# A change to a kernel

A Trainium2 kernel in Tile. Each change is traced through the code before it is run; then its result is given, and at the end why.

## The inputs

From the reference program:

~~~python
D_MODEL = 1024
BATCH = 1
SEQ = 1024
DEPTH = 1
GRID_W = 64
HEAD_DIM = 64
D_MIX = D_MODEL
A_HEADS = 8
A_KV_HEADS = 2
B_HEADS = 8
A_WIDTH = A_HEADS * HEAD_DIM
A_KV_WIDTH = A_KV_HEADS * HEAD_DIM
B_WIDTH = B_HEADS * HEAD_DIM
SPLITS = (A_WIDTH, A_KV_WIDTH, A_KV_WIDTH, A_WIDTH, B_WIDTH, B_WIDTH, B_WIDTH, B_WIDTH)
D_IN = sum(SPLITS)
Q_BLOCK = 128
AXIS_DIM = HEAD_DIM // 2
ROPE_PAIRS = AXIS_DIM // 2
ROPE_THETA = 10000.0
NA_KH = 8
NA_KW = 16
NA_COL_BLOCK = 16
NA_BAND = NA_COL_BLOCK + NA_KW
EPS = 1e-6
kernel_name = "hymba_gqa_axialrope_natten_encoder"
_drawn_inputs = setup_inputs
def setup_inputs(seed: int = 0) -> dict:
    key = jax.random.key(seed)
    ks = jax.random.split(key, 9)
    x = jax.random.normal(ks[0], (BATCH, SEQ, D_MODEL), jnp.float32)
    norm_gain = 1.0 + 0.02 * jax.random.normal(ks[1], (DEPTH, D_MODEL), jnp.float32)
    w_in = jax.random.normal(ks[2], (DEPTH, D_MODEL, D_IN), jnp.float32) * D_MODEL ** -0.5
    q_norm_a = 1.0 + 0.02 * jax.random.normal(ks[3], (DEPTH, HEAD_DIM), jnp.float32)
    k_norm_a = 1.0 + 0.02 * jax.random.normal(ks[4], (DEPTH, HEAD_DIM), jnp.float32)
    na_rpb = 0.02 * jax.random.normal(ks[5], (DEPTH, B_HEADS, 2 * NA_KH - 1, 2 * NA_KW - 1), jnp.float32)
    w_out = jax.random.normal(ks[6], (DEPTH, D_MIX, D_MODEL), jnp.float32) * D_MIX ** -0.5
    final_norm_gain = 1.0 + 0.02 * jax.random.normal(ks[7], (D_MODEL,), jnp.float32)
    return {"x": x, "norm_gain": norm_gain, "w_in": w_in, "q_norm_a": q_norm_a,
            "k_norm_a": k_norm_a, "na_rpb": na_rpb, "w_out": w_out,
            "final_norm_gain": final_norm_gain}
def setup_inputs(seed=0):
    import zlib
    import numpy as np
    out = dict(_drawn_inputs(seed))
    spreads = {}
    factors = {'norm_gain': 8.0,
     'q_norm_a': 8.0,
     'k_norm_a': 8.0,
     'na_rpb': 34.614,
     'final_norm_gain': 8.194}
    for name, (base, spread) in spreads.items():
        noise = np.random.default_rng([zlib.crc32(name.encode()), seed]).standard_normal(out[name].shape)
        drawn = base * np.exp(spread * noise) if base else spread * noise
        out[name] = __import__('jax').numpy.asarray(drawn.astype(out[name].dtype))
    for name, factor in factors.items():
        out[name] = (out[name] * factor).astype(out[name].dtype)
    return out
~~~

## The kernel

This version passes the check below. Parts that the changes do not touch are left out, as marked.

~~~python
from contextlib import ExitStack
import numpy as np
import concourse.bass as bass
import concourse.tile as tile
from concourse import mybir
from concourse._compat import with_exitstack
F32 = mybir.dt.float32
F16 = mybir.dt.float16
BF16 = mybir.dt.bfloat16
AF = mybir.ActivationFunctionType
OP = mybir.AluOpType
AX = mybir.AxisListType
PSUM = bass.MemoryType.PSUM
P = 128
KC = 8
NU = 8
GC = 256
NH = 8
D = 64
NX = 4
BASE_A, BASE_B = (1.72, 2.6, 2.8), (1.7, 1.6, 2.0)
HAND = 6
SKEW_A, SKEW_B, LATER = 5, 4, 17
FILL_A = [(4, 5.0), (7, 4.2)]
FILL_A_END = 3.6
CHUNKS_A = 264
FILL_B = []
# ... lines 28 to 34 stand in the diff
AREA, MIX = 34816, 51328
RING, VB1 = 5, 24576
SLOTS = {"both": (16384, 2048, 4), "qc": (24576, 2048, 2), "stg1": (28672, 2048, 3), "stg": (18432, 2048, 3),
         "t": (0, 3072, 3), "ptb": (9216, 3072, 3), "th": (32896, 2048, 1), "y": (32896, 2048, 1),
         "p32": (AREA + 14464, 3072, 1)}
ORDER = (0, 7, 1, 2, 3, 4, 5, 6)
KVA, QA, QB, KB, VB, GATE, GB = 0, 1, 3, 5, 7, 9, 11
ROW0 = [min(max(r - 4, 0), 8) for r in range(16)]
class Flow:
    def __init__(self):
        self.slot = 0
        self.due = {}
# ... lines 47 to 49 left out
        self.base = None
# ... lines 51 to 54 left out
    def at(self, delay, pos, fn, *a):
        self.due.setdefault((self.slot + delay, pos), []).append((fn, a))
    def job(self, eng, cost, fn, *a, delay=1, late=1, key=None):
        self.jobs.append((late, self.slot + delay, self.number(), eng, cost, fn, a, key, self.tail))
# ... lines 59 to 74 left out
    def work(self, eng, early=None, more=False):
# ... lines 76 to 79 left out
        while True:
            due = [j for j in self.jobs if j[3] == eng and j[1] <= self.slot]
            kept = sum(j[4] for j in due if j[0] == 0 and j[8] == self.slot)
            due = sorted((j for j in due if j[0] == 0 or j[4] / 2 < self.left[eng] - kept),
                         key=lambda j: (j[8] == self.slot, *j[:3]))
# ... lines 85 to 90 left out
    def run(self, pos):
        for fn, a in self.due.pop((self.slot, pos), []):
            fn(*a)
    def add(self, *gens):
        self.queue += gens
    def fill(self, n):
        self.credit += n
        while self.credit >= 1.0 and self.queue:
            try:
                next(self.queue[0])
                self.credit -= 1.0
            except StopIteration:
                self.queue.pop(0)
        if not self.queue:
            self.credit = 0.0
    def step(self, n, first=None, second=None, last=None):
        if self.base:
            us = self.base[0] + 0.654 * n
            self.budget = {"act": us - self.base[1], "dve": us - self.base[2]}
        self.run("pre")
        self.work("act", self.early)
        if first:
            first()
        if self.early is not None:
            self.tail = self.slot
            self.work("act", more=True)
            self.tail = -1
        if second:
            second()
        self.run("mid")
        self.work("dve")
        self.run("post")
        self.fill(n)
        if last:
            last()
        self.run("end")
        self.slot += 1
@with_exitstack
def kernel_body(ctx: ExitStack, tc: tile.TileContext, x: bass.AP, w: bass.AP, wo: bass.AP,
# ... lines 130 to 132 left out
    act, dve, pool, pe, sp = nc.scalar, nc.vector, nc.gpsimd, nc.tensor, nc.sync
    one = ctx.enter_context(tc.tile_pool(name="one", bufs=1))
    wraw = ctx.enter_context(tc.tile_pool(name="wraw", bufs=2))
    whl = ctx.enter_context(tc.tile_pool(name="whl", bufs=2))
    tiny = ctx.enter_context(tc.tile_pool(name="tiny", bufs=8))
    ps_v = ctx.enter_context(tc.tile_pool(name="ps_v", bufs=2, space=PSUM))
    ps_p = ctx.enter_context(tc.tile_pool(name="ps_p", bufs=2, space=PSUM))
    scores = ExitStack()
    ps_s = scores.enter_context(tc.tile_pool(name="ps_s", bufs=2, space=PSUM))
    ctx.enter_context(tc.manual_schedule(engines={pe.engine}))
    fl = Flow()
    at, job = fl.at, fl.job
# ... lines 145 to 158 left out
    def area(off, shape, dt):
        return carve(ar, off + 16384, shape, dt)
    turn = {}
    def slot(kind, shape, dt):
        off, size, n = SLOTS[kind]
        k = turn[kind] = turn.get(kind, -1) + 1
        off += k % n * size
        return area(off, shape[1:], dt) if off < AREA else carve(rq, off - AREA, shape[1:], dt)
    def w4(i, shape, dt, name):
        return carve(ar, i * 4096, shape[1:], dt)
    def r6(i, shape, dt, name):
        if i >= 2:
            return carve(rq, (i - 2) * 6144, shape[1:], dt)
        return one.tile(shape, dt, tag=f"r{i}", name=name)
    def tn(name, n=1, tag="t"):
        return tiny.tile([P, n], F32, tag=tag, name=name)
    raw, wp, late, x2 = {}, {}, {}, {}
    def load_w(g):
# ... lines 177 to 183 stand in the diff
    ones = area(0, [P], F32)[:1]
# ... lines 185 to 190 stand in the diff
    def load_x(u):
        xts.append(w4(u % NX, [P, 1024], F32, f"x{u}"))
        (act if u == 0 else sp).dma_start(xts[u], rows_of(x, u, 1024, 0, 1024))
    sp.dma_start(grow, dap(gain_in, 0, [[1024, 1], [1, 1024]]))
    load_x(0)
    for c in range(2):
        cs = slice(c * 512, (c + 1) * 512)
        pe.matmul(gain[:, cs], ones, grow[:, cs], start=True, stop=True)
    raw[0] = wraw.tile([P, KC, GC], F32, tag="raw", name="raw0")
    for i in range(2):
        sp.dma_start(raw[0][:, 4 * i:4 * i + 4], w[0, :, 4 * i:4 * i + 4])
    load_x(1)
    raw[1] = wraw.tile([P, KC, GC], F32, tag="raw", name="raw1")
    def load_w1(*cs):
        for i in cs:
            sp.dma_start(raw[1][:, 2 * i:2 * i + 2], w[1, :, 2 * i:2 * i + 2])
# ... lines 207 to 215 left out
    def scale_gain():
        dve.tensor_reduce(out=col(GXI), in_=gain, axis=AX.X, op=OP.max, apply_absolute_value=True)
# ... lines 218 to 220 left out
    def tables_in():
        sp.dma_start(qkg, dap(qk_gain, 0, [[0, P], [D, 4], [1, D]]))
        for k in range(2):
            sp.dma_start(tabs[:, k], rope[k])
    def tables():
        for k, dst in ((0, GQ), (2, GK)):
            dve.tensor_reduce(out=col(dst), in_=qkg[:, k, :], axis=AX.X, op=OP.max, apply_absolute_value=True)
            dve.tensor_scalar(col(dst), col(dst), 1e-30, 2.0 ** -12, op0=OP.max, op1=OP.mult)
        dve.tensor_tensor(col(SCA), col(GQ), col(GK), op=OP.mult)
        dve.tensor_scalar(col(SCA), col(SCA), 0.125, None, op0=OP.mult)
        dve.tensor_scalar(col(NSA), col(SCA), -1.0, None, op0=OP.mult)
        dve.tensor_scalar(col(SHA), col(SCA), 1e-30, -1.0 / LN_P, op0=OP.max, op1=OP.mult)
        dve.reciprocal(col(SHA), col(SHA))
        for dst in (GQ, GK):
            dve.reciprocal(col(dst), col(dst))
        for k in range(4):
            dve.tensor_scalar(qkg[:, k, :], qkg[:, k, :], col(GQ if k < 2 else GK), None, op0=OP.mult)
    def scale_tab(k):
        pool.tensor_tensor(tabs[:, k], tabs[:, k % 2], qkg[:, k:k + 1, :].to_broadcast([P, NU, D]), op=OP.mult)
    hT = [one.tile([P, KC, 1024], F16, tag=f"hT{i}", name=f"hT{i}") for i in range(2)]
    xhl, xr = {}, {}
    def x_sq(u, e):
        xhl[u] = carve(ar, MIX + 4096 * (u % 4), [2, 1024], F16)
        xr[u] = tn(f"xs{u}", 2, "xs")
        junk = xhl[u][:, 0].bitcast(BF16)
        if e is act:
            act.activation(junk, xts[u], AF.Square, accum_out=xr[u][:, :1])
        else:
            dve.tensor_tensor_reduce(out=junk, in0=xts[u], in1=xts[u], scale=1.0, scalar=0.0, op0=OP.mult,
                                     op1=OP.add, accum_out=xr[u][:, :1])
    def x_rs(u):
        t = xr[u]
        dve.tensor_scalar(t[:, :1], t[:, :1], 1.0 / 1024, EPS, op0=OP.mult, op1=OP.add)
        pool.tensor_tensor(t[:, 1:], t[:, :1], mh[:, :1], op=OP.pow)
        pool.tensor_tensor(t[:, 1:], t[:, 1:], col(GX), op=OP.mult)
    def x_y(u):
# ... lines 257 to 262 stand in the diff
    def x_t(u, i):
        sp.dma_start_transpose(hT[i][:, :, u * P:(u + 1) * P], xhl[u][:, i])
    banks, own = [], []
    def proj_tile(name):
        if not banks:
            return ps_p.tile([P, 2, GC], F32, tag="pj", name=name)
        if not own:
            own.extend(ps_p.tile([P, 2, GC], F32, tag="pj", name=f"pjb{i}") for i in range(2))
        if "tail" in late and len(own) < 3:
            own.insert(0, banks[3].rearrange("p (a b) -> p a b", b=GC))
        own.append(own.pop(0))
        return own[-1]
    spare = [ps_v.tile([P, 512], F32, tag="pv", name=f"pv{i}") for i in range(2)][::-1]
    wss = {}
    def alloc_wp(g):
        if g == 13:
            wp[g] = tuple(t[:, :2048].rearrange("p (k c) -> p k c", c=GC) for t in late["r"])
            return
        if g < 15:
            t = whl.tile([P, 2, KC, GC], F16, tag="whl", name=f"whl{g}")
        else:
            if g == 15:
                late["w"] = one.tile([P, 2, 2, KC, GC], F16, tag="hT0", name="whl15")
# ... lines 286 to 291 stand in the diff
            act.activation(wp[g][0].bitcast(BF16), raw[g], AF.Square, accum_out=wss[g][0])
            return
        late["half"] = tn("wssh", 1, "ws")
        act.activation(wp[g][0][:, :4].bitcast(BF16), raw[g][:, :4], AF.Square, accum_out=late["half"])
    QUARTERS = [slice(i, i + 2) for i in range(0, KC, 2)]
    def squares(g, delay):
        wss[g] = [tn(f"wss{g}_{k}", 1, "ws") for k in range(4)]
        def quarter(i):
            o = late["r"][0][:, 2048:2560].bitcast(BF16) if "b" in late else va_more
            act.activation(o.rearrange("p (k c) -> p k c", c=GC), raw[g][:, QUARTERS[i]], AF.Square, accum_out=wss[g][i])
            if i == 3:
                job("act", 0, pend.append, g, delay=2 if "b" in late else 1, late=0, key=("sq", g))
        for i in range(4):
            job("act", 0.75 if g < 13 else 1.0, quarter, i, delay=delay, late=3 if g < 13 else 1.2, key=("sq", g))
    def prep_a2(g):
        dve.tensor_tensor_reduce(out=wp[g][0][:, 4:].bitcast(BF16), in0=raw[g][:, 4:], in1=raw[g][:, 4:], scale=1.0,
                                 scalar=late["half"], op0=OP.mult, op1=OP.add, accum_out=wss[g][0])
    def prep_b(g, pt=None):
        if pt is None:
            pt = spare[-1][:, 264 + g:265 + g]
        top = [a.bitcast(BF16)[:, 1:2] for a in (mh[:, :1], *wss[g])]
        n = len(wss[g])
        for i in range(n):
            pe.matmul(pt, top[0].to_broadcast([P, P]), top[1 + i], start=i == 0, stop=i == n - 1)
        t = wss[g][0]
# ... lines 317 to 324 stand in the diff
        ready.add(g)
        n = KC if g == 0 else KC // 2
        for i in range(0, KC, n):
            s = slice(i, i + n)
            dve.scalar_tensor_tensor(wp[g][1][:, s], raw[g][:, s], col(S_ + g), wp[g][0][:, s], op0=OP.mult, op1=OP.subtract)
        if g > 1:
            prep_e(g)
    def split(g):
        alloc_wp(g)
        def hi(i):
            q = QUARTERS[i]
            act.activation(wp[g][0][:, q], raw[g][:, q], AF.Copy, scale=col(S_ + g))
            job("dve", 1.0 if "b" in late else 0.72, lo, i, delay=0, late=0.5 if g > 11 else 2, key=g)
        def lo(i):
            q = QUARTERS[i]
            dve.scalar_tensor_tensor(wp[g][1][:, q], raw[g][:, q], col(S_ + g), wp[g][0][:, q], op0=OP.mult, op1=OP.subtract)
# ... lines 341 to 343 left out
            prep_e(g)
            if g + 2 < 17:
                at(1, "pre", load_w, g + 2)
            if g > 14:
                t = wraw.tile([P, 2, 1024], F32, tag="raw", name=f"x2{g}")
                for i in range(2):
                    have_x2(ORDER[2 * g - 26 + i], t[:, i])
        for i in range(4):
            job("act", 0.3 if g == 14 else 0.6, hi, i, late=0.5 if g > 11 else 2, key=g)
    ready, scaled = set(), set()
    def prep_e(g):
        dve.reciprocal(col(RC + g), col(S_ + g))
        if g < 13:
            dve.tensor_scalar(col(RC + g), col(RC + g), col(GXI), None, op0=OP.mult)
        if g in (KVA, QA, QA + 1):
            t = col(EC + g)
            dve.reciprocal(t, col(RC + g))
            dve.tensor_tensor(t, t, t, op=OP.mult)
            dve.tensor_scalar(t, t, EPS, None, op0=OP.mult)
        if g >= GATE and g < 13:
            dve.tensor_scalar(col(G2 + g - GATE), col(RC + g), 0.5, None, op0=OP.mult)
        if g == KB + 1:
            fin_scales()
        if GB <= g < 13:
            vfac(g - GB)
    pend = []
    want = set()
    def need_w(g):
        if g not in scaled:
            fl.need(("sq", g), lambda: g in pend or g in scaled)
            fl.urgent()
            sums_now(True)
        fl.need(g, lambda: g in ready)
# ... lines 377 to 379 left out
    def prep(g):
        if g < 3:
            d = PREP.get(g, 1)
            at(d + 1, "pre", prep_a, g)
            at(d + 2, "mid", pend.append, g)
# ... lines 385 to 387 left out
    def sums_now(force=False):
        while pend and (force or "b" not in late and late.get("head", 2) == 2 and (pend[0] < 3 or fl.slot >= late.get("again", 0))):
            g = pend.pop(0)
            late["again"] = fl.slot + 2
            prep_b(g)
            try_split(g)
            if g < 3:
                at(1, "pre", prep_c, g)
                at(1, "post", prep_d, g)
                at(2, "pre", load_w, g + 2)
    def fin_scales():
        for hh in range(2):
# ... lines 400 to 404 left out
    def vfac(hh):
        t = tn(f"vf{hh}", 1, "ws")
# ... lines 407 to 417 left out
    def proj_pair(g, up, lhs, evac):
        need_w(g)
        pt = proj_tile(f"pj{g}_{up}")
        hi, lo = wp[g]
        trips = ((0, hi), (0, lo), (1, hi))
        if (g, up) in ((KVA, 0), (QA, 0)):
            seq = [(k, a, b) for a, b in ((0, hi), (1, hi), (0, lo)) for k in range(KC)]
        else:
            seq = [(k, a, b) for k in range(KC) for a, b in trips]
        for i in range(2):
            ops = [((pt[:, i], lhs(a, k, 2 * up + i), b[:, k]), dict(start=n == 0, stop=n == 23))
                   for n, (k, a, b) in enumerate(seq)]
            yield from chunks(ops, 6, (lambda: evac(pt)) if i else None)
    def from_h(a, k, u):
        return hT[a][:, k, u * P:(u + 1) * P]
    kTa = r6(0, [P, NU, 3, P], F16, "kTa")
    va_all = r6(1, [P, 3072], F16, "va")
    va_more = va_all[:, 2080:2592].bitcast(BF16)
    va = va_all[:, :NU * 4 * D].rearrange("p (u h d) -> p u h d", u=NU, h=2)
# ... lines 437 to 442 stand in the diff
        if g == KVA:
            both = slot("both", [P, 2, 2, nh, D], F32)
        else:
            both = (area((20480, 24576, MIX - 8192, MIX - 4096)[up], [2, 2, nh, D], F32) if g == QA + 1 else
                    w4(4 + up, [P, 2, 2, nh, D], F32, f"qn{g}_{up}"))
        qn, t2 = both[:, 0], both[:, 1]
        sq = t2
        t = tiny.tile([P, 2, NU], F32, tag="t8", bufs=4, name=f"nt{g}_{up}")
        def a():
            act.activation(qn, s3, AF.Copy)
            act.activation(sq, s3, AF.Square)
# ... lines 454 to 456 left out
            pool.tensor_tensor(t[:, 1, :n], t[:, 0, :n], mh[:, :n], op=OP.pow)
        def c():
            rs = t[:, 1, :n].rearrange("p (a h) -> p a h", a=2)[:, :, :, None].to_broadcast([P, 2, nh, D])
            dve.tensor_tensor(qn, qn, rs, op=OP.mult)
            C = tabs[:, 2 * kq, 2 * up:2 * up + 2, None, :].to_broadcast([P, 2, nh, D])
            Sn = tabs[:, 2 * kq + 1, 2 * up:2 * up + 2, None, :].to_broadcast([P, 2, nh, D])
            for a0, b0 in ((0, 32), (32, 0)):
                pool.tensor_tensor(t2[:, :, :, a0:a0 + 32], qn[:, :, :, b0:b0 + 32], Sn[:, :, :, a0:a0 + 32],
                                   op=OP.mult)
            qc = area(MIX - 12288 + 2048 * (up % 2), [2, nh, D], F32) if g == QA + 1 else slot("qc", [P, 2, nh, D], F32)
            dve.tensor_tensor(qc, qn, C, op=OP.mult)
# ... lines 468 to 474 stand in the diff
            g = QA + hh
# ... lines 476 to 482 stand in the diff
                    sp.dma_start_transpose(qTa[hh][:, 2 * up:2 * up + 2].rearrange("p i h t -> p (i h) t"),
                                           stg.rearrange("p i a b -> p (i a b)"))
                at(d, "post", tr)
            norm_rope(g, up, pt, 4, 0, fin)
        yield from proj_pair(QA + hh, up, from_h, evac)
    def kva_gen(up):
        def evac(pt):
            both = slot("stg1", [P, 8, P], F16)
            stg, stg_l = both[:, :6].rearrange("p (i a) b -> p i a b", a=3), both[:, 6:]
            vs = pt[:, :, P:].rearrange("p a (h d) -> p a h d", d=D)
            at(1, "pre", lambda: act.activation(va[:, 2 * up:2 * up + 2, :, :D], vs, AF.Copy, scale=2.0 ** -14))
            def vlo():
                for i in range(2):
                    dve.scalar_tensor_tensor(va[:, 2 * up + i, :, D:], vs[:, i], 2.0 ** -14,
                                             va[:, 2 * up + i, :, :D], op0=OP.mult, op1=OP.subtract)
            at(1, "mid", vlo)
            def fin(k):
# ... lines 500 to 517 stand in the diff
    khh = one.tile([P, NH, 1024], F16, tag="khh", name="khh")
    def qb_gen(hh, up):
        def evac(pt):
            stg = slot("stg", [P, 2, 2, 2, 2, D], F16)
            p4 = pt.rearrange("p a (h e d) -> p a h e d", e=2, d=D)
            def hi():
                for e in range(2):
                    act.activation(stg[:, :, :, e, e, :], p4[:, :, :, e, :], AF.Copy, scale=2.0 ** -14)
            def lo():
                for e in range(2):
                    for i in range(2):
                        dve.scalar_tensor_tensor(stg[:, i, :, e, 1 - e, :], p4[:, i, :, e, :], 2.0 ** -14,
                                                 stg[:, i, :, e, e, :], op0=OP.mult, op1=OP.subtract)
                j = 2 * up % 4
                sp.dma_start_transpose(qTb[hh][up // 2][:, j:j + 2].rearrange("p j h t -> p (j h) t"),
                                       stg.rearrange("p i a b c d -> p (i a b c d)"))
            job("act", 0.8, hi, late=0)
            job("dve", 1.2, lo, late=0)
        yield from proj_pair(QB + hh, up, from_h, evac)
    khs = {}
    def kb_gen(hh, pr, R):
# ... lines 539 to 541 left out
        hi, lo = wp[KB + hh]
        pt = proj_tile(f"kb{hh}_{pr}_{R}").rearrange("p a b -> p (a b)")
        ops = []
        for k in range(KC):
            for a, b in ((0, hi), (1, hi), (0, lo)):
                ops.append(((pt, b[:, k, pr * P:(pr + 1) * P], hT[a][:, k, R * 512:(R + 1) * 512]),
                            dict(start=len(ops) == 0, stop=len(ops) == 23)))
        def evac():
            if R == 0:
                khs[0] = slot("stg", [P, 1024], F16)
            kt = khs[0]
            cs = slice(R * 512, (R + 1) * 512)
            pp = 2 * hh + pr
            job("act", 0.6, lambda: act.activation(kt[:, cs], pt, AF.Copy, scale=2.0 ** -14), late=0)
            job("dve", 0.7, lambda: dve.scalar_tensor_tensor(klo[:, pp, cs], pt, 2.0 ** -14, kt[:, cs],
                                                          op0=OP.mult, op1=OP.subtract), late=0)
            if R == 1:
                def cp():
                    for e in range(2):
                        for half in range(2):
                            sp.dma_start(khh[half * D:(half + 1) * D, 2 * pp + e], kt[e * D:(e + 1) * D])
                at(1, "post", cp)
        yield from chunks(ops, 3, evac)
    vb = [carve(rq, 0, [NU, 4, 2 * D + 2], F16), area(VB1, [NU, 4, 2 * D + 2], F16)]
    def vb_gen(hh, up):
        def evac(pt):
# ... lines 568 to 570 left out
            job("act", 0.6, lambda: act.activation(v[:, :, :, :D], p4, AF.Copy, scale=2.0 ** -14), late=0)
            def lo():
                for i in range(2):
                    dve.scalar_tensor_tensor(v[:, i, :, v_lo], p4[:, i], 2.0 ** -14, v[:, i, :, :D],
                                             op0=OP.mult, op1=OP.subtract)
            job("dve", 0.9, lo, late=0)
        yield from proj_pair(VB + hh, up, from_h, evac)
    mixA, mixB = {}, {}
    def g_gen(g, up, mix, cols, isb):
        def evac(pt):
            th = slot("th", [P, 2, GC], F32)
# ... lines 582 to 598 left out
            if g == 12 and up == 2:
                at(0, "end", alloc_x2)
        yield from proj_pair(g, up, from_h, evac)
    def group(g, gens):
        def first(gen):
            prep(g + 1)
            yield from gen
        return [first(gens[0]) if g < 16 else gens[0], *gens[1:]]
    pv, sums, pts, hls = {}, {}, {}, {}
    rsum = {}
    def a_qk(i, hh, u, h):
        s = ps_s.tile([P, 1024], F32, tag="s", name=f"s{hh}_{u}_{h}")
# ... lines 611 to 616 left out
        nm = tn(f"nm{hh}_{u}_{h}")
        o = 4096 * (i % RING)
        hl, p32 = carve(ar, o, [2, 1024], F16), carve(ar, o + 2048, [1024], F32)
        dve.tensor_tensor_reduce(out=hl[:, 1].bitcast(BF16), in0=s, in1=col(SHA).to_broadcast([P, 1024]), scale=col(NSA),
                                 scalar=3e38, op0=OP.add, op1=OP.min, accum_out=nm)
        if h == 0:
            rsum[hh, u] = tn(f"sum{hh}_{u}", 4, "sum")
        act.activation(p32, s, AF.Exp, bias=nm, scale=col(SCA), accum_out=rsum[hh, u][:, h:h + 1])
        at(0, "mid", lambda: act.activation(hl[:, 0], p32, AF.Copy))
        hls[hh, u, h] = (hl, p32)
    def a_lo(i, hh, u, h):
        hl, p32 = hls.pop((hh, u, h))
        dve.tensor_tensor(hl[:, 1], p32, hl[:, 0], op=OP.subtract)
        if i % 4 == 3:
            pt = one.tile([P, 16, P], F16, tag="gain", name=f"pt{hh}_{u}_{h}")
        else:
            pt = carve(ar, 4096 * RING + 2048 + 4096 * (i % 4), [16, P], F16)
        sp.dma_start_transpose(pt, hl.rearrange("p a b -> p (a b)"))
        pts[hh, u, h] = pt
    def a_pv(i, hh, u, h):
        if h == 0:
            if hh + u:
                spare[:] = [ps_v.tile([P, 512], F32, tag="pv", name=f"pv{hh}_{u}"), spare[0]]
            pv[hh, u] = spare[0].rearrange("p (h d) -> p h d", h=4)
# ... lines 641 to 646 left out
        if h == 3:
            def evac():
                sm4 = rsum.pop((hh, u))
                dve.reciprocal(sm4, sm4)
                dve.tensor_scalar(sm4, sm4, col(RC + KVA), 2.0 ** 14, op0=OP.mult, op1=OP.mult)
                m = mixA[u // 2][:, u % 2, hh * GC:(hh + 1) * GC].rearrange("p (h d) -> p h d", d=D)
# ... lines 653 to 656 left out
    def load_bias(hh, m):
        b = bias[hh] = carve(rq, 8320, [4, 384], F32) if hh else area(18432, [4, 384], F32)
        sp.dma_start(b, rpb[hh])
        sp.dma_start(m, colmask)
# ... lines 661 to 665 left out
        hh, h4i = divmod(h, 4)
# ... lines 667 to 681 left out
    def b_scores(u, hs):
        a, n = keys(u)
        ks = slice(a * P, (a + n) * P)
        q = {h: qTb[h // 4][u // 4][:, u % 4, h % 4] for h in hs}
        for h in hs:
            at_s = bank("sb")
            sbs[u, h] = at_s[:, :n * P]
            pe.matmul(sbs[u, h], q[h], khh[:, h, ks], start=True, stop=False)
        for h in hs:
            r = slice(h % 2 * D, h % 2 * D + D)
            pe.matmul(sbs[u, h], q[h][r], late["klo"][r, h // 2, ks], start=False, stop=True)
        if pend:
            g = pend.pop(0)
            prep_b(g, at_s[:, 400 + g:401 + g])
            try_split(g)
    def b_qk(u, p):
        hh = p // 2
# ... lines 699 to 701 left out
        t, p32 = slot("t", [P, 2, w], F32), slot("p32", [P, 2, w], F32)
        hl = t.rearrange("p e k -> p (e k)").bitcast(F16).rearrange("p (a k) -> p a k", a=2)
        for e in range(2):
# ... lines 705 to 707 left out
            nm = tn(f"nm{u}_{h}")
            dve.tensor_tensor_reduce(out=t[:, e], in0=sbs.pop((u, h)), in1=b, scale=col(NSB + hh), scalar=3e38,
                                     op0=OP.add, op1=OP.min, accum_out=nm)
            act.activation(p32[:, e], t[:, e], AF.Exp, bias=nm, scale=-1.0)
        p32 = p32.rearrange("p e k -> p (e k)")
        act.activation(hl[:, 0], p32, AF.Copy, scale=2.0 ** 14)
        hls["b", u, p] = (hl, p32)
    def b_lo(u, p):
        hl, p32 = hls.pop(("b", u, p))
        dve.scalar_tensor_tensor(hl[:, 1], p32, 2.0 ** 14, hl[:, 0], op0=OP.mult, op1=OP.subtract)
        shape = [P, 4 * keys(u)[1], P]
        if ub.index((u, p)) >= LATER and "pt4" not in late:
            late["pt4"] = whl.tile([P, 2, KC, GC], F16, tag="whl", name="pt4").rearrange("p a k c -> p (a k c)")
# ... lines 721 to 723 left out
        if "ring" in late:
# ... lines 725 to 727 left out
            pt = (late["pt4"][:, :n].rearrange("p (a b) -> p a b", b=P) if k == 3 else
                  area(SLOTS["ptb"][0] + k * SLOTS["ptb"][1], shape[1:], F16))
        else:
            pt = slot("ptb", shape, F16)
        sp.dma_start_transpose(pt, hl.rearrange("p a k -> p (a k)"))
# ... lines 733 to 738 left out
    def b_pv_head(u, h, pt_hi, pt_lo):
        hh = h // 4
        a, n = keys(u)
        if h % 4 == 0:
            spare[:] = [bank("pvb"), spare[0]]
            pv["b", u, hh] = spare[0][:, :4 * (D + 1)].rearrange("p (h d) -> p h d", h=4)
# ... lines 745 to 750 left out
        if h % 4 == 3:
            def evac():
                if (u // 2, hh * GC) not in ready:
                    job("dve", 0.85, evac, late=0)
                    return
                s4 = tn(f"sumb{u}_{hh}", 4, "sumb")
# ... lines 757 to 760 left out
                m = mixB[u // 2][:, u % 2, hh * GC:(hh + 1) * GC].rearrange("p (h d) -> p h d", d=D)
# ... lines 762 to 767 left out
    def os_start(u):
        if not all({("b", u, c), ("a", u // 2, c * GC)} <= ready for c in range(2)):
            at(1, "post", os_start, u)
            return
        t = rws[u] = tn(f"os{u}", 4, "os")
        k = ORDER.index(u)
        hl = one.tile([P, 2, 1024], F16, tag=f"q{k % 2}0" if k > 3 else "gain", name=f"mhl{u}")
        osp[u] = [hl[:, 0], hl[:, 1]]
        ms = mixed(u)
        cs = [slice(i * 512, (i + 1) * 512) for i in range(2)]
        def sq():
            act.activation(late["r"][0][:, 2048:2560].bitcast(BF16), ms[0], AF.Square, accum_out=t[:, 0:1])
            job("dve", 0.95, scale, delay=0, late=0, key=("os", u))
        def scale():
            junk = late["r"][1][:, 2048:2560] if k else osp[u][0][:, cs[1]]
            dve.tensor_tensor_reduce(out=junk.bitcast(BF16), in0=ms[1], in1=ms[1], scale=1.0, scalar=t[:, 0:1],
                                     op0=OP.mult, op1=OP.add, accum_out=t[:, 1:2])
            dve.tensor_scalar(t[:, 1:2], t[:, 1:2], 2.0 ** -30, 1e-36, op0=OP.mult, op1=OP.add)
            pool.tensor_tensor(t[:, 2:3], t[:, 1:2], mh[:, :1], op=OP.pow)
            for i in range(2):
                job("act", 0.72, hi, i, delay=1, late=0, key=("os", u))
        def hi(i):
            act.activation(osp[u][0][:, cs[i]], ms[i], AF.Copy, scale=t[:, 2:3])
            job("dve", 0.8, lo, i, delay=0, late=0, key=("os", u))
        def lo(i):
            dve.scalar_tensor_tensor(osp[u][1][:, cs[i]], ms[i], t[:, 2:3], osp[u][0][:, cs[i]], op0=OP.mult, op1=OP.subtract)
# ... lines 794 to 797 left out
    def os_c(u):
        mT[u] = [m.bitcast(F16).rearrange("p (a b) -> p a b", b=P) for m in mixed(u)]
        for k in range(2):
            sp.dma_start_transpose(mT[u][k], osp[u][k])
        at(1, "end", turn_x2, u)
# ... lines 803 to 812 left out
    def in_turn(fn, *a):
        lane.append((fn, a))
        if len(lane) == 1:
            fn(*a)
            at(1, "end", next_load)
    def next_load():
        lane.pop(0)
        if lane:
            lane[0][0](*lane[0][1])
            at(1, "end", next_load)
# ... lines 823 to 826 left out
    def load_x2(u):
        if u not in loaded:
            loaded.add(u)
            sp.dma_start(x2[u], rows_of(x, u, 1024, 0, 1024))
    def out_gen(jobs, done=()):
        pt = proj_tile(f"po{jobs[0][0]}_{jobs[0][1]}")
        rw = tn(f"rw{jobs[0][0]}_{jobs[0][1]}", 2, "rw")
        def add():
            for i, (u, g) in enumerate(jobs):
                cs = slice((g - 13) * GC, (g - 12) * GC)
                load_x2(u)
                dve.scalar_tensor_tensor(x2[u][:, cs], pt[:, i], rw[:, i:i + 1], x2[u][:, cs], op0=OP.mult, op1=OP.add)
        def put():
            k = turn["ov"] = turn.get("ov", -1) + 1
            o = late["ov"][:, k % 2]
            for i in range(2):
                act.activation(o[:, i], pt[:, i], AF.Copy, scale=rw[:, i:i + 1])
            (u, g), (v, _) = jobs
            for i, n in ((0, 2),) if u == v else ((0, 1), (1, 1)):
                w = jobs[i][0]
                cs = slice((g - 13) * GC, (g - 13 + n) * GC)
                load_x2(w)
                pool.tensor_tensor(x2[w][:, cs], x2[w][:, cs], o[:, i:i + n].rearrange("p a c -> p (a c)"), op=OP.add)
# ... lines 850 to 856 left out
        for i, (u, g) in enumerate(jobs):
            need_w(g)
            fl.need(("os", u), lambda: u in mT)
# ... lines 860 to 864 left out
            hi, lo = wp[g]
            seq = [(mT[u][a][:, k], b[:, k]) for k in range(KC) for a, b in ((0, hi), (0, lo), (1, hi))]
# ... lines 867 to 869 left out
    def fin_a(u, h):
        if h == 0:
            fts[u] = (tn(f"of{u}", 4, "of"), slot("y", [P, 2, 512], BF16))
        t, y = fts[u]
        act.activation(y[:, h], x2[u][:, h * 512:(h + 1) * 512], AF.Square, accum_out=t[:, h:h + 1])
        if h:
            job("dve", 2.0, fin_b, u, delay=0, late=2)
    def fin_b(u):
        t = fts[u][0]
        dve.tensor_tensor(t[:, 2:3], t[:, 0:1], t[:, 1:2], op=OP.add)
        dve.tensor_scalar(t[:, 2:3], t[:, 2:3], 1.0 / 1024, EPS, op0=OP.mult, op1=OP.add)
        pool.tensor_tensor(t[:, 3:], t[:, 2:3], mh[:, :1], op=OP.pow)
        for h in range(2):
            cs = slice(h * 512, (h + 1) * 512)
            dve.scalar_tensor_tensor(x2[u][:, cs], x2[u][:, cs], t[:, 3:], late["gout"][:, cs], op0=OP.mult, op1=OP.mult)
            (act if u == ORDER[-1] and h else sp).dma_start(rows_of(out, u, 1024, h * 512, 512), x2[u][:, cs])
    UP = range(4)
    PAIR = 8.0
    with tc.manual_schedule(engines={act.engine, dve.engine, pool.engine, sp.engine}):
        x_sq(0, act)
# ... lines 890 to 956 stand in the diff
    fl.add(*group(5, [kb_gen(0, pr, R) for pr in range(2) for R in range(2)]))
    fl.add(*group(6, [kb_gen(1, pr, R) for pr in range(2) for R in range(2)]))
    def bias_gen():
        def go():
            make = load_bias(0, carve(rq, 8448, [384], F32))
            for h in range(4):
                job("dve", 0.5, make, h, delay=5, late=2)
        at(8, "pre", go)
        return
        yield
    fl.add(bias_gen())
    fl.add(*group(7, [vb_gen(0, up) for up in UP]))
    fl.add(*group(8, [vb_gen(1, up) for up in UP]))
    for i in range(2):
        fl.add(*group(GATE + i, [g_gen(GATE + i, up, mixA, slice(i * GC, i * GC + GC), False) for up in UP]))
    for up in UP:
        mixA[up] = carve(ar, MIX + 4096 * up, [2, 512], F32)
    def run_units(m, skew, parts, n, hooks=None, by_hand=0):
        hand = ExitStack()
        for i in range(m + skew):
            if i == by_hand:
                hand.enter_context(tc.manual_schedule(engines={e.engine for e in (act, dve, pool, sp)}))
            if hooks:
                hooks(i)
            fl.step(n(i), *parts(i, skew))
# ... lines 982 to 984 left out
    def rates(head, rest):
        per = [r for n, r in head for _ in range(n)]
        return lambda i: per[i] if i < len(per) else rest
    n_head = sum(n for n, _ in FILL_A)
    mid = (CHUNKS_A - sum(n * r for n, r in FILL_A) - FILL_A_END * SKEW_A) / (64 - n_head) + 0.02
    fl.base = BASE_A
# ... lines 991 to 997 left out
    with run_units(64, SKEW_A, parts_a, rates(FILL_A + [(64 - n_head, mid)], FILL_A_END), by_hand=HAND):
        pass
    for up in UP:
# ... lines 1001 to 1004 left out
    gb = [[g_gen(GB + i, up, mixB, slice(i * GC, i * GC + GC), True) for up in UP] for i in range(2)]
    fl.add(ahead(GB + 1, gb[0][0]), gb[1][0], gb[0][3], gb[1][3], gb[0][1], gb[0][2], ahead(14, gb[1][1]), gb[1][2])
    ub = [(u, p) for u in ORDER for p in range(NH // 2)]
    late["b"] = True
    def hooks(i):
        if i == 0:
# ... lines 1011 to 1013 left out
            sp.dma_start(late["inner"], headmask)
# ... lines 1015 to 1018 left out
        if 4 < i <= 8:
            for e in range(2):
                at(1, "post", narrow, 2 * (i - 5) + e)
        if i == 25:
            late["gout"] = one.tile([P, 1024], F32, tag="gain", name="gain_o")
            sp.dma_start(late["gout"], dap(gain_out, 0, [[0, P], [1, 1024]]))
# ... lines 1025 to 1030 left out
    fl.add(ahead(15, outs(13)), ahead(16, outs(14)), row(a, 13), outs(15), row(b, 13), outs(16), row(a, 15), row(b, 15))
# ... lines 1032 to 1035 left out
    def hooks2(i):
        hooks(i)
        for u, k in zip(ORDER, SPLIT_AT):
            if i - 3 == k:
                at(0, "post", os_start, u)
    for u in ORDER[4:7]:
        fl.add(*out_row(u))
    fl.base, fl.early = BASE_B, 1.2
# ... lines 1044 to 1053 left out
    fl.base, fl.early, fl.budget = None, None, {}
    late["tail"] = True
    fl.step(0)
    os_start(ORDER[7])
    while fl.queue:
        fl.step(PAIR / 2)
    while ORDER[7] not in mT:
        fl.step(0)
    for u in ORDER[7:]:
        fl.add(*out_row(u))
        while fl.queue:
            fl.step(PAIR)
    for _ in range(3):
        fl.step(0)
# ... lines 1068 to 1096 left out
def _layout(x, norm_gain, w_in, q_norm_a, k_norm_a, na_rpb, w_out, final_norm_gain):
# ... lines 1098 to 1101 left out
    wo = np.asarray(w_out)[0].reshape(8, 128, 4, 256).transpose(2, 1, 0, 3)
    q, k = np.asarray(q_norm_a)[0], np.asarray(k_norm_a)[0]
    return {
        "x": np.asarray(x)[0], "w": w, "wo": wo, "gain_in": np.asarray(norm_gain)[0],
# ... lines 1106 to 1109 left out
_INS = ["x", "w", "wo", "gain_in", "gain_out", "qk_gain", "rpb", "rope", "colmask", "headmask"]
_OUTS = [((1, 1024, 1024), "float32")]
def kernel(**inputs):
# ... lines 1113 to 1119 left out
    for name in _INS:
        a = np.ascontiguousarray(laid[name])
        arrays[f"in_{name}_dram"] = a
        args.append(nc.dram_tensor(f"in_{name}_dram", a.shape, _mybir.dt.from_np(a.dtype), kind="ExternalInput").ap())
    for i, (shape, dtype) in enumerate(_OUTS):
        dt = _mybir.dt.from_np(np.dtype(dtype))
        args.append(nc.dram_tensor(f"out_{i}_dram", shape, dt, kind="ExternalOutput").ap())
# ... lines 1127 to 1131 left out
~~~

## The check

Each version is built for the chip and then run in the instruction-level simulator with its race detector on. The run must end, and the outputs must be finite and agree with the reference within bounds. A version can fail by a data race, a semaphore race, a deadlock, NaN or inf, wrong values, a read of memory that it has not written, or a refusal by the build. The simulator fills memory that was never written with NaN and refuses most reads of bytes that still belong to an earlier tile. Tile gives a tile its slot at its first write; tiles of one tag take their slots in the order in which the code first writes them, while other ready work may be reordered; a deadlock over slots is found when the kernel is built.

## Change 1, to the kernel above

~~~diff
--- before.py
+++ after.py
@@ -28,7 +28,7 @@
 FILL_B_END = 4.2
 SPLIT_AT = (4, 8, 12, 16, 20, 24, 28)
 X2_BEHIND = {0: (0, 1), 1: (2,), 2: (3,), 3: (4,), 4: (5,), 5: (6,), 6: (7,)}
-PREP = {2: 4, 3: 0, 4: 2}
+PREP = {2: 3}
 NEG = -1.0e37
 EPS = 1e-6
 LN_P = 14.0 * float(np.log(2.0))
@@ -177,7 +177,7 @@
         raw[g] = wraw.tile([P, KC, GC], F32, tag="raw", name=f"raw{g}")
         if g in gate:
             pool.tensor_copy(raw[g][:, 0, :1], xr[gate[g]][:, 1:])
-        (sp if "b" in late else pool).dma_start(raw[g], w[g] if g < 13 else wo[g - 13])
+        (sp if "b" in late or g < 4 else pool).dma_start(raw[g], w[g] if g < 13 else wo[g - 13])
         if g >= 3:
             squares(g, 4)
     xts, gate = [], {}
@@ -185,6 +185,10 @@
     grow = one.tile([P, 1024], F32, tag="gain", name="gain_i")[:1]
     gain = ps_s.tile([P, 1024], F32, tag="s", name="gain_p")
     dve.memset(ones, 1.0)
+    ident = area(1024, [P], F32)
+    pool.memset(ident, 1.0)
+    pool.affine_select(out=ident, in_=ident, pattern=[[-1, P]], compare_op=OP.is_equal, fill=0.0, base=0,
+                       channel_multiplier=1)
     mh = one.tile([P, NU], F32, name="mh")
     pool.memset(mh, -0.5)
     qkg = one.tile([P, 4, D], F32, name="qkg")
@@ -257,6 +261,27 @@
         dve.scalar_tensor_tensor(xts[u], xts[u], xr[u][:, 1:], gain, op0=OP.mult, op1=OP.mult)
         act.activation(xhl[u][:, 0], xts[u], AF.Copy)
         x_t(u, 0)
+    def x_scale(u):
+        dve.scalar_tensor_tensor(xts[u], xts[u], xr[u][:, 1:], gain, op0=OP.mult, op1=OP.mult)
+    def x_hi(u):
+        act.activation(xhl[u][:, 0], xts[u], AF.Copy)
+        x_t(u, 0)
+    def tp(u, *ks):
+        if not xT:
+            xT.append(ps_s.tile([P, KC, P], F32, tag="s", name="xT"))
+        for k in ks:
+            pe.transpose(xT[0][:, k], xts[u][:, k * P:(k + 1) * P], ident)
+    def tp_hi(u, half):
+        ks = slice(4 * half, 4 * half + 4)
+        act.activation(hT[0][:, ks, u * P:(u + 1) * P], xT[0][:, ks], AF.Copy)
+    def tp_lo(u):
+        cs = slice(u * P, (u + 1) * P)
+        dve.tensor_tensor(hT[1][:, :, cs], xT[0], hT[0][:, :, cs], op=OP.subtract)
+    def busy(n):
+        b = ident.bitcast(BF16)
+        for _ in range(n):
+            pe.matmul(spare[0][:, :256], b[:, :P], b, start=True, stop=True)
+    xT = []
     def x_lo(u, e):
         e.tensor_tensor(xhl[u][:, 1], xts[u], xhl[u][:, 0], op=OP.subtract)
         x_t(u, 1)
@@ -286,6 +311,12 @@
             t = late["w"][:, g - 15]
         wp[g] = (t[:, 0], t[:, 1])
     def prep_a(g):
+        if g == 2:
+            wss[g] = [tn(f"wss{g}_{k}", 1, "ws") for k in range(4)]
+            for i in range(4):
+                act.activation(va_more.rearrange("p (k c) -> p k c", c=GC), raw[g][:, QUARTERS[i]], AF.Square,
+                               accum_out=wss[g][i])
+            return
         alloc_wp(g)
         wss[g] = [tn(f"wss{g}", 1, "ws")]
         if g:
@@ -317,8 +348,10 @@
         dve.tensor_scalar(t, pt, -2.0 ** -27, 1e-30, op0=OP.mult, op1=OP.add)
         pool.tensor_tensor(col(S_ + g), t, mh[:, :1], op=OP.pow)
         scaled.add(g)
-    def prep_c(g):
-        for i in range(0, KC, KC // 2):
+    def prep_c(g, halves=(0, 1)):
+        if g not in wp:
+            alloc_wp(g)
+        for i in [KC // 2 * h for h in halves]:
             s = slice(i, i + KC // 2)
             act.activation(wp[g][0][:, s], raw[g][:, s], AF.Copy, scale=col(S_ + g))
     def prep_d(g):
@@ -437,6 +470,8 @@
     v_hi, v_lo = slice(0, D + 1), slice(D + 2, 2 * D + 2)
     qTa = [carve(rq, 8192 * i, [NU, 4, P], F16) for i in range(2)]
     klo1 = carve(rq, 16384, [NU, P], F16)
+    def lag(g, up):
+        return 1 if g == QA + 1 or (g, up) in ((KVA, 0), (QA, 0)) else 0
     def norm_rope(g, up, src, nh, kq, done):
         n = 2 * nh
         s3 = src.rearrange("p a (h d) -> p a h d", d=D)
@@ -468,7 +503,7 @@
             pool.tensor_tensor(qn, qc, t2, op=OP.add)
         at(1, "pre", a)
         at(1, "post" if g == QA + 1 else "mid", b)
-        at(2 if g == QA + 1 else 1, "post", c)
+        at(1 + lag(g, up), "post", c)
         done(qn)
     def qa_gen(hh, up):
         def evac(pt):
@@ -476,7 +511,7 @@
             stg = slot("stg1", [P, 2, 4, P], F16)
             a, b = (0, D) if hh == 0 else (D, 0)
             def fin(q):
-                d = 4 if hh else 2
+                d = 4 if hh else 2 + lag(g, up)
                 at(d, "pre", lambda: act.activation(stg[:, :, :, a:a + D], q, AF.Copy))
                 at(d, "mid", lambda: dve.tensor_tensor(stg[:, :, :, b:b + D], q, stg[:, :, :, a:a + D], op=OP.subtract))
                 def tr():
@@ -500,18 +535,18 @@
                 def hi():
                     act.activation(stg[:, :, :2, :D], k, AF.Copy)
                     act.activation(stg[:, :, :2, D:], k, AF.Copy)
-                at(2, "pre", hi)
+                at(2 + lag(KVA, up), "pre", hi)
                 def lo():
                     for h, to in ((0, stg[:, :, 2]), (1, stg_l)):
                         dve.tensor_tensor(to.rearrange("p i (e d) -> p i e d", d=D),
                                           k[:, :, h, None, :].to_broadcast([P, 2, 2, D]),
                                           stg[:, :, h].rearrange("p i (e d) -> p i e d", d=D), op=OP.subtract)
-                at(2, "mid", lo)
+                at(2 + lag(KVA, up), "mid", lo)
                 def tr():
                     sp.dma_start_transpose(kTa[:, 2 * up:2 * up + 2].rearrange("p i a t -> p (i a) t"),
                                            both[:, :6].rearrange("p a b -> p (a b)"))
                     sp.dma_start_transpose(klo1[:, 2 * up:2 * up + 2], stg_l.rearrange("p a b -> p (a b)"))
-                at(2, "post", tr)
+                at(2 + lag(KVA, up), "post", tr)
             norm_rope(KVA, up, pt[:, :, :P], 2, 1, fin)
         yield from proj_pair(KVA, up, from_h, evac)
     qTb = [[one.tile([P, 4, 4, P], F16, tag=f"q{i}{R}", name=f"qTb{i}{R}") for R in range(2)] for i in range(2)]
@@ -890,67 +925,99 @@
         scale_gain()
         prep_a(0)
         load_w1(2, 3)
+        load_x(2)
+        load_x(3)
         x_rs(0)
-        x_y(0)
+        x_scale(0)
+        busy(20)
+        tp(0, 0, 1, 2)
         prep_a2(0)
         prep_b(0)
+        tp(0, *range(3, 8))
         x_sq(1, act)
-        prep_c(0)
+        load_x(4)
+        tp_hi(0, 0)
+        prep_c(0, (0,))
         x_rs(1)
-        load_x(2)
-        x_lo(0, dve)
-        x_y(1)
-        load_x(3)
+        x_scale(1)
+        tp_hi(0, 1)
+        prep_c(0, (1,))
+        tp_lo(0)
+        prep_d(0)
+        k, q = [kva_gen(up) for up in UP], group(1, [qa_gen(0, up) for up in UP])
+        fl.add(k[0], q[0], k[1], q[1], k[2], q[2], k[3], q[3], *group(2, [qa_gen(1, up) for up in UP]))
+        fl.fill(1)
         prep_a(1)
-        x_lo(1, pool)
-        prep_d(0)
+        tp(1, *range(8))
+        fl.fill(3)
+        load_x(5)
+        tp_hi(1, 0)
+        tp_hi(1, 1)
+        tp_lo(1)
         tables_in()
+        prep_b(1)
+        fl.fill(4)
+        fl.slot += 1
         x_sq(2, act)
-        load_x(4)
         x_rs(2)
-        load_x(5)
+        prep_c(1)
+        x_scale(2)
+        prep_d(1)
+        x_sq(3, act)
+        x_hi(2)
+        x_rs(3)
+        fl.run("pre")
+        x_scale(3)
+        x_lo(2, dve)
+        x_hi(3)
+        load_x(6)
         prep_e(0)
-        x_sq(3, act)
-        x_y(2)
-        x_rs(3)
-    k, q = [kva_gen(up) for up in UP], group(1, [qa_gen(0, up) for up in UP])
-    fl.add(k[0], q[0], k[1], q[1], k[2], k[3], q[2], q[3], *group(2, [qa_gen(1, up) for up in UP]))
-    fl.step(PAIR)
-    prep_b(1)
-    prep_c(1)
-    x_y(3)
-    x_lo(3, dve)
-    x_sq(4, act)
-    tables()
-    scale_tab(2)
-    x_rs(4)
-    x_y(4)
-    x_lo(4, dve)
-    x_lo(2, dve)
-    x_sq(5, act)
-    x_rs(5)
-    load_x(6)
-    scale_tab(0)
-    x_y(5)
-    prep_d(1)
-    x_sq(6, act)
-    x_lo(5, dve)
-    x_rs(6)
-    x_y(6)
+        fl.run("mid")
+        x_lo(3, dve)
+        prep_e(1)
+        x_sq(4, act)
+        x_sq(5, act)
+        fl.run("post")
+        fl.fill(PAIR)
+        fl.run("end")
+        fl.slot += 1
+        fl.run("pre")
+        x_rs(4)
+        tables()
+        x_scale(4)
+        x_rs(5)
+        x_hi(4)
+        x_scale(5)
+        x_lo(4, dve)
+        x_hi(5)
+        load_x(7)
+        x_lo(5, dve)
+        for i in (2, 3, 0, 1):
+            scale_tab(i)
+        fl.run("mid")
+        x_sq(6, act)
+        x_rs(6)
+        fl.run("post")
+        fl.fill(PAIR)
+        fl.run("end")
+        fl.slot += 1
+    fl.run("pre")
+    x_scale(6)
+    x_hi(6)
+    fl.run("mid")
     x_lo(6, dve)
-    load_x(7)
-    scale_tab(3)
-    x_sq(7, dve)
-    prep_e(1)
-    gate[2] = 6
-    scale_tab(1)
+    load_w(2)
+    x_sq(7, act)
     x_rs(7)
-    x_y(7)
-    load_w(2)
-    gate[3] = 5
+    x_scale(7)
+    x_hi(7)
     x_lo(7, dve)
     load_w(3)
-    for p in range(8):
+    fl.run("post")
+    fl.fill(PAIR)
+    fl.run("end")
+    fl.slot += 1
+    for p in range(5):
         fl.step(PAIR)
     fl.add(*group(3, [qb_gen(0, up) for up in UP]))
     fl.add(*group(4, [qb_gen(1, up) for up in UP]))
~~~

### Trace

1. The hunks, in the diff's order.
- `PREP` keeps only `{2: 3}`.
- `load_w` issues g < 4 from `sp`.
- `ident` is new: `area(1024, [P], F32)`, made by two pool instructions.
- New helpers are `x_scale`, `x_hi`, `tp`, `tp_hi`, `tp_lo`, `busy` and `xT` (PSUM tag "s").
- `prep_a(2)` takes four squares into `va_more` and tag "ws", without `alloc_wp`.
- `prep_c` gains halves and a late `alloc_wp`.
- `lag` moves the rope stages of (KVA,0) and (QA,0) by one slot.
- The opening is rewritten: units 0 and 1 go through PE, the order is k0,q0,k1,q1,…, slots 0 to 3 are unrolled by hand, then come 5 steps.

2. Who owns the bytes of `ident`? `area` adds 16384, so it holds 17408 to 17920 of `ar`; `ones` ends at 16896. `xts` use `w4(0..3)`, below 16384. `w4(4+up)` for QA up 0 is 16384 to 20480 and covers `ident`. Its first write is `a()` of q0: q0 is projected by the fill of slot 1, so `a` is due at slot 2 "pre". The last reader is `tp(1, *range(8))` in slot 0. The overwrite is traced later, and both are views of one tracked tile. Closed.

3. Are the PE operands legal? `tp` writes [P,128] fp32 into `xT[0][:, k]`, 512 bytes, four per 2 KiB bank, never crossing one. Input and output are both fp32. `xT` is 4096 bytes, two banks, in the second slot of "s"; `gain` holds the first. The sum is 4 + 2 + 2 = 8 banks, as before. `tp_lo` has one PSUM input and one SBUF input. `tp_hi` is ACT reading PSUM and writing SBUF. Pool touches only SBUF.

4. Does `xT` get reused too early, or a bank collide? The order is tp(0,0..2), prep_b(0), tp(0,3..7), tp_hi(0,0), tp_hi(0,1), tp_lo(0), then tp(1). The WAR from `tp_lo(0)` to `tp(1)` is in trace order, so Tile waits. The Trainium skill names a same-bank access by two engines as a collision. Tile serialises such pairs inside one tensor. These transposes do not accumulate, so cleared bits cost nothing.

5. Is the layout right? `hT[0][p, k, t]` receives y[t, k*128+p], the same arrangement that `x_t` gives. `tp_lo` forms y minus the fp16 high part, as `x_lo` does.

6. `busy(20)` writes `spare[0][:, :256]`, which is pv1 because of `[::-1]`, before `prep_b(0)` writes pv0. Formerly pv0 was written first. Does the third "pv" tile then deadlock? It is written at hh+u = 1, with `spare` = [new, pv1]; pv0 has no later user, so a slot is free if slots come from a pool of free ones. Only a strict rotation would make it wait on pv1, which may still be used by `prep_b`. A pool of free slots is what Tile's allocator is described as using. The operands are `ident` bits as bf16, 0 and 1, finite, and the result is unread; `a_pv` later overwrites on the same PE queue. Its start flags are left out, but PSUM was equally unprepared before this change. A small risk stays.

7. The first matmuls. `proj_pair` has 48 matmuls, 8 chunks of 6. fill(1) takes u 0, (0,hi), k 0..5: `hT[0]` of unit 0 and `wp[0]` are both traced. fill(3) ends u 0 and needs `tp_lo(0)` and `prep_d(0)`, both earlier. fill(4) takes u 1, after `tp_lo(1)`. `need_w(0)` finds g scaled and ready.
- Could a queue cycle arise? ACT runs prep_a(1), tp_hi(1,·); DVE runs tp_lo(0), prep_d(0), tp_lo(1); PE runs fill(1), tp(1), fill(3), prep_b(1), fill(4). Every edge points back in trace order, so no cycle.

8. Loads on `sp`. `load_x(4)` refills w4(0) after all tp(0); `load_x(5)` after tp(1); `load_x(6)` after x_hi(2) and x_lo(2); `load_x(7)` after x_lo(3). `raw[2]` needs raw0 freed by prep_d(0), and `raw[3]` needs raw1 freed by prep_d(1), traced in slot 1. The `xhl` slots: x_sq(6) reuses those of unit 2 after x_t(2,1); x_sq(7) those of unit 3. These hold.

9. Rope timing with `lag`.
- k0: `a` slot 1 pre, `b` slot 1 mid. `prep_e(0)` comes just before that "mid"; `c` is slot 2 post.
- `tables` and `scale_tab` 2,3,0,1 are traced earlier in slot 2, and 2,3 read tabs 0,1 before these are overwritten.
- hi, lo and tr of k0 are slot 3, after `c`.
- q0: `b` slot 2 mid after `prep_e(1)`; `c` slot 3 post; stage d = 3, slot 4.
- k1: evac slot 2, `c` slot 3, hi slot 4.
- "stg1" has 3 slots: q1 reuses k0's in slot 5, k2 reuses q0's in slot 6, each after the transposes of the former owner. The "t8" ring of 4 never holds more than about three live tiles.

10. Hidden units per fill. k1 (slot 2) and q1 (slot 3) read units 2,3, finished in slot 1. k2 and q2 (slots 4, 5) read 4,5, finished in slot 2. k3 (slot 6) and q3 (slot 7) read 6,7, finished in slot 3. Total fills are 8×4 + 5×8 = 72, against 8 + 64 = 72 before; the slot count is also 9 as before.

11. Weight group 2. `prep(2)` runs at q0's start in slot 1, so prep_a is slot 5 (raw[2] was loaded in slot 3) and the append slot 6 mid. `prep_b` handles four sums with `start=i == 0`. "ws" then carries 4 tiles of g 2 and 4 of g 3, eight slots, the older three being free. `prep_c(2)` in slot 7 or 8 allocates `wp[2]`, whose "whl" slot is wp0's; k3, its last reader, is traced in slot 6. prep_d follows at "post", before the fill in slot 8 that asks for g 2. `try_split` and the callers of `sums_now` other than `need_w` are left out.
- `va_more` starts at element 2080, past `va`'s 2048, and has 512 bf16 per write, matching a quarter of 2×256. The jobs of g 3 write the same junk on ACT.

12. Forecast: no printed line yields a fault. The riskiest new access is `busy` on pv1 ahead of pv0, closed by pv0 having no user after the third tile enters `spare`. Next is `ident` under q0's `qn`, closed by trace order. A pass is expected, with deadlock over the "pv" slots as the main alternative.

Verdict before the run: it passes the check (chance of passing: 74 in 100).

### Result

The version passed the check. It also gave the right result on a Trainium2 chip.

## Why change 1 passed

A near version deadlocked:

~~~text
DeadlockException: Deadlock detected!
Tile whl2_613 (needed by I-615, InstActivation from kernel.py::317) is waiting for a slot of tag 'whl' of pool 'whl' (bufs=2); all of that tag's slots are held by whl0_119, whl1_184.
Tile raw4_830 (needed by I-831, InstDMACopy from kernel.py::180) is waiting for a slot of tag 'raw' of pool 'wraw' (bufs=2); all of that tag's slots are held by raw2_464, raw3_476.
If the tiles on a line above must be live at the same time, raise bufs= for their tag or give some of them another tag.
  line 1187, in kernel: with _tile.TileContext(nc, schedule_with_timeline_sim=True) as tc:
~~~

From that version to this one:

~~~diff
--- before.py
+++ after.py
@@ -312,4 +312,10 @@
         wp[g] = (t[:, 0], t[:, 1])
     def prep_a(g):
+        if g == 2:
+            wss[g] = [tn(f"wss{g}_{k}", 1, "ws") for k in range(4)]
+            for i in range(4):
+                act.activation(va_more.rearrange("p (k c) -> p k c", c=GC), raw[g][:, QUARTERS[i]], AF.Square,
+                               accum_out=wss[g][i])
+            return
         alloc_wp(g)
         wss[g] = [tn(f"wss{g}", 1, "ws")]
@@ -344,4 +350,6 @@
         scaled.add(g)
     def prep_c(g, halves=(0, 1)):
+        if g not in wp:
+            alloc_wp(g)
         for i in [KC // 2 * h for h in halves]:
             s = slice(i, i + KC // 2)
~~~

The easiest place to break was the slot of tag `whl` for group 2. That tag has `bufs=2`, held by `whl0` and `whl1`. `prep(2)` runs as q0 starts in slot 1, so `PREP = {2: 3}` puts `prep_a(2)` at slot 5 "pre". The last projection reading `wp[0]`, k3, is filled only in slot 6.

Here `prep_a` for `g == 2` sends its squares to `va_more` and returns. `wp[2]` is taken in `prep_c` by `if g not in wp: alloc_wp(g)`, at the earliest slot 7 "pre", after k3's matmuls are traced.

The near version went through `alloc_wp(g)` in `prep_a`, so a Square was the first write of `whl2`; the message has an activation, I-615, waiting while `whl0` and `whl1` hold the slots. The rest of the cycle is not in the message. It likely runs over PE, which `tc.manual_schedule(engines={pe.engine})` keeps in trace order: `prep_b(2)`'s matmul reads the Square's sum, group 2 enters `pend` in slot 6 "mid", and if `sums_now`, whose callers other than `need_w` are left out, runs before k3's last chunk, that matmul stands ahead of k3 matmuls, while `whl0` is released only after k3. ACT's own order is less likely to close it, since slot 5 lies outside the block that orders ACT by hand and k2's evacuation may be moved ahead of the waiting Square. The `raw4` line likely follows, since `raw2` waits for group 2's split.

The deciding rule, a slot taken at first write and freed after the last access, read or write, comes from Tile; the message fits it.

The trace in hindsight. The forecast was right. Step 11 decided it: `prep_c(2)` allocates `wp[2]`, whose slot is `whl0`'s, and k3, the last reader, is traced in slot 6. It did not say that a first write in slot 5 would have locked up. The recounts hold: 72 chunks and 9 slots before and after, eight chunks per pair, k3 in slot 6, eight "ws" slots for the four sums each of groups 2 and 3.

Step 6 rested on a guess about free slots for "pv"; the pass settles that doubt, and the near version's message names `whl` and `raw`, not `pv`. Step 6 also left the start flags of `a_pv` unseen, and step 11 `try_split` and the callers of `sums_now` other than `need_w`; the pass settles these for this version.

To carry over. When a reordered prologue moves a projection later, compare the slot of the first write into a two-slot weight tag, scratch writes included, with the slot of the last matmul reading the older tile. Check also whether an instruction that depends on that write stands ahead of that matmul in a queue kept in trace order.
